# A change to a kernel

A Trainium2 kernel in Tile. Each change is traced through the code before it is run; then its result is given, and at the end why.

## The inputs

From the reference program:

~~~python
D_MODEL = 1024
BATCH = 1
SEQ = 1024
DEPTH = 1
HEAD_DIM = 64
Q_BLOCK = 128
EPS = 1e-6
NEG = -1e30
FORCE_SCORE = 1e4
SB_HEADS = 8
SB_W = SB_HEADS * HEAD_DIM
NSA_HEADS = 8
NSA_GROUPS = 2
NSA_HPG = NSA_HEADS // NSA_GROUPS
NSA_W = NSA_HEADS * HEAD_DIM
NSA_KV_W = NSA_GROUPS * HEAD_DIM
CMP_LEN = 32
CMP_STRIDE = 16
SEL_BLOCK = 64
SEL_TOPN = 4
WINDOW = 256
HGRN_HEADS = 4
HGRN_DK = 128
HGRN_DV = 128
HGRN_K_W = HGRN_HEADS * HGRN_DK
HGRN_V_W = HGRN_HEADS * HGRN_DV
HGRN_CHUNK = 64
N_BRANCH = 3
IN_SPLITS = (SB_W, SB_W, SB_W, NSA_W, 6 * NSA_KV_W, 3 * NSA_HEADS, HGRN_K_W, HGRN_K_W, HGRN_V_W, HGRN_V_W, N_BRANCH * D_MODEL)
IN_WIDTH = sum(IN_SPLITS)
PEER_HEADS = 8
PEER_NKEYS = 128
PEER_EXPERTS = PEER_NKEYS * PEER_NKEYS
PEER_TOPK = 16
PEER_QDIM = 128
PEER_TOK_CHUNK = 128
kernel_name = "hybrid_sb_nsa_hgrn2_peer"
_drawn_inputs = setup_inputs
def setup_inputs(seed: int = 0) -> dict:
    key = jax.random.key(seed)
    ks = jax.random.split(key, 20)
    f32 = jnp.float32
    nrm = lambda k, shape, s: jax.random.normal(k, shape, dtype=f32) * s
    L, D = DEPTH, D_MODEL
    return {
        "x": nrm(ks[0], (BATCH, SEQ, D), 1.0),
        "norm_mix": 1.0 + nrm(ks[1], (L, D), 0.02),
        "norm_ffn": 1.0 + nrm(ks[2], (L, D), 0.02),
        "w_in": nrm(ks[3], (L, D, IN_WIDTH), D ** -0.5),
        "nsa_w_cmp_k": nrm(ks[4], (L, CMP_LEN * HEAD_DIM, HEAD_DIM), (CMP_LEN * HEAD_DIM) ** -0.5),
        "nsa_w_cmp_v": nrm(ks[5], (L, CMP_LEN * HEAD_DIM, HEAD_DIM), (CMP_LEN * HEAD_DIM) ** -0.5),
        "nsa_cmp_pe": nrm(ks[6], (L, CMP_LEN, HEAD_DIM), 0.1),
        "hgrn_norm": 1.0 + nrm(ks[7], (L, HGRN_V_W), 0.02),
        "hgrn_lower_bounds": nrm(ks[8], (L, HGRN_K_W), 0.1),
        "w_branch_sb": nrm(ks[9], (L, SB_W, D), SB_W ** -0.5),
        "w_branch_nsa": nrm(ks[10], (L, NSA_W, D), NSA_W ** -0.5),
        "w_branch_hgrn": nrm(ks[11], (L, HGRN_V_W, D), HGRN_V_W ** -0.5),
        "w_out": nrm(ks[12], (L, D, D), 0.5 * D ** -0.5),
        "peer_w_q": nrm(ks[13], (L, D, PEER_HEADS * PEER_QDIM), D ** -0.5),
        "peer_sub_keys": nrm(ks[14], (L, 2, PEER_NKEYS, PEER_QDIM // 2), (PEER_QDIM // 2) ** -0.5),
        "peer_u": nrm(ks[15], (L, PEER_EXPERTS, D), D ** -0.5),
        "peer_v": nrm(ks[16], (L, PEER_EXPERTS, D), (PEER_HEADS * PEER_TOPK) ** -0.5),
        "norm_final": 1.0 + nrm(ks[17], (D,), 0.02),
    }
def setup_inputs(seed=0):
    import zlib
    import numpy as np
    out = dict(_drawn_inputs(seed))
    spreads = {}
    factors = {'norm_mix': 6.514,
     'norm_ffn': 64.0,
     'nsa_cmp_pe': 32.329,
     'hgrn_norm': 22.961,
     'norm_final': 8.267}
    for name, (base, spread) in spreads.items():
        noise = np.random.default_rng([zlib.crc32(name.encode()), seed]).standard_normal(out[name].shape)
        drawn = base * np.exp(spread * noise) if base else spread * noise
        out[name] = jnp.asarray(drawn.astype(out[name].dtype))
    for name, factor in factors.items():
        out[name] = (out[name] * factor).astype(out[name].dtype)
    return out
~~~

## The kernel

This version passes the check below. Parts that the changes do not touch are left out, as marked.

~~~python
# ... lines 1 to 3 stand in the diff
import numpy as np
import concourse.bacc as bacc
import concourse.bass as bass
import concourse.tile as tile
from concourse import mybir
from concourse._compat import with_exitstack
F32 = mybir.dt.float32
F16 = mybir.dt.float16
BF16 = mybir.dt.bfloat16
I32 = mybir.dt.int32
U32 = mybir.dt.uint32
U8 = mybir.dt.uint8
AF = mybir.ActivationFunctionType
ALU = mybir.AluOpType
AX = mybir.AxisListType
# ... lines 19 to 27 stand in the diff
NEGB = -(2.0 ** 100)
LOG_EXP = "natural_log_exp_and_others"
SW, SH, SH2, SM_ = 2.0 ** 9, 2.0 ** 6, 2.0 ** 3, 2.0 ** 3
SO = (2.0 ** 5, 2.0 ** 4, 2.0)
PS = 1.0 / (SW * SH)
EPS = 1e-6
SGT, SA = 2.0 ** 10, 2.0 ** 4
NEXP = 16384
TOPK = 16
SLOPES = [2.0 ** -(h + 1) for h in range(8)]
B_SBQ, B_SBK, B_SBV, B_NQ, B_NKV, B_NG = 0, 4, 8, 12, 16, 22
B_HQ, B_HF, B_HI, B_HG, B_MG, B_WO, B_PQ = 23, 27, 31, 35, 39, 63, 71
NBLK = 79
class Part:
    def __init__(self, i, t0, n):
        self.i, self.t0, self.n = i, t0, n
        self.nt, self.ti0 = n // 128, t0 // 128
        self.first, self.last = t0 == 0, t0 + n == T
PARTS = [Part(i, i * 256, 256) for i in range(4)]
DENSE = PARTS[1:3]
TD = DENSE[0].t0
class Traced(Exception):
    pass
class Pool:
    caps, held, given, made, slots, labels, low = {}, {}, {}, {}, {}, {}, set()
    def __init__(self, pool, name, bufs):
        self.pool, self.name, self.bufs = pool, name, bufs
    def tile(self, shape, dt, tag=None, name=None, bufs=None):
        kw = {} if tag is None else {"tag": tag}
        if bufs is not None:
            kw["bufs"] = bufs
        key = self.name, tag
        made = Pool.made.setdefault(key, [])
        if key in Pool.slots:
            kw = {"tag": f"{tag}.{Pool.slots[key][len(made)]}", "bufs": 1}
        t = self.pool.tile(shape, dt, name=name, **kw)
        tag = t.tensor.tag if hasattr(t, "tensor") else t.tag
        Pool.caps[tag] = kw.get("bufs") or self.bufs
        Pool.held[tag] = self.name
        Pool.given[key] = tag
        made.append(t.tensor.name if hasattr(t, "tensor") else t.name)
        return t
EARLY, LATE = ("per", "w2", "ps_z", "ps_tr", "ps_ov"), ("late", "ps_a")
WIN = 2 ** 13 / 2.4
SEM = {"DVE": 24.0, "ACT": 23.0, "POOL": 259.0, "SP": 17.0, "PE": 46.0}
# ... lines 73 to 78 left out
ENGINES = {mybir.EngineType.PE: "PE", mybir.EngineType.DVE: "DVE", mybir.EngineType.Activation: "ACT", mybir.EngineType.Pool: "POOL", mybir.EngineType.SP: "SP"}
def free_mask(ap, sz, known={}):
    key = (sz, *(tuple(x) for x in ap))
    if key not in known:
        m = (1 << max(1, sz // 2)) - 1
        for s, c in reversed(ap):
            if s and c > 1:
                st, blk, n, res, pos = max(1, abs(s) * sz // 2), m, 1, 0, 0
                while c:
                    if c & 1:
                        res |= blk << (pos * st)
# ... lines 90 to 92 left out
                m = res
        known[key] = m
    return known[key]
class Op:
    def __init__(self, ins, k):
        self.ins, self.k, self.name, self.eng, self.kind = ins, k, ins.name, ENGINES[ins.engine], type(ins).__name__
        self.dma = self.kind == "InstDMACopy"
        self.func = getattr(ins, "func", None)
        self.outs = [self.access(x) for x in ins.outs if getattr(x, "bass_ap", None) is not None]
        self.reads = [self.access(x) for x in ins.ins if getattr(x, "bass_ap", None) is not None]
        self.done, self.order = set(), set()
        self.rank = float(k)
        self.cost()
    def access(self, x):
        b = x.bass_ap
        t, sz, ap = b.tensor, mybir.dt.size(x.dtype), [list(y) for y in x.ap]
        dram = bass.MemoryType.DRAM in str(getattr(t, "space", bass.MemoryType.DRAM))
# ... lines 110 to 114 left out
    def cost(self):
# ... lines 116 to 118 left out
        psum = any(bass.MemoryType.PSUM in str(getattr(a[0], "space", "")) for a in acc)
        half = all(a[2] == 2 for a in acc)
        i = self.ins
        if self.dma:
            self.busy, self.lag = {"SP": 440.0 if self.reads[0][2] == 4 else 372.0, "ACT": 384.0, "POOL": 1325.0}[self.eng], 0.0
            o, r = self.outs[0], self.reads[0]
            if self.eng == "POOL":
# ... lines 126 to 132 left out
        elif self.eng == "PE":
            wide = self.reads[-1][1][-1][1] if not self.outs else self.outs[0][1][0][1]
            if self.reads[0][2] == 4:
                self.busy = 109.0 * n / 128 if i.is_transpose else max(117.0 if wide <= 64 else 223.0, 1.682 * n)
                if i.is_transpose:
                    self.busy = 109.0 if n >= 128 else 83.0
            else:
                self.busy = max(117.0 if "float16" in str(i.ins[0].dtype) and "bf" not in str(i.ins[0].dtype) else 80.0, 0.4235 * n) if n <= 128 else 0.4235 * n
            self.lag = self.busy + 177
        elif self.eng == "ACT":
            if self.kind == "InstLoadActFuncSet":
                self.busy, self.lag = 1290.0, 1290.0
            else:
                self.busy = (52.0 if psum else 98.0) + ((180.0 if n < 1024 else 92.0) if len(self.outs) > 1 else 0.0) + 0.832 * n
                self.lag = self.busy + 115
        elif self.eng == "DVE":
            fast = not psum and (half or (self.kind in ("InstMemset", "InstTensorCopy", "InstTensorScalarPtr") and sum(1 for a in self.reads if math.prod([c for _, c in a[1][1:]]) > 1) <= 1))
            self.busy = 68 + (0.521 if fast else 1.042) * n
            if self.kind in ("InstMatchReplace", "InstMaxIndex"):
                self.busy += 52 if n >= 128 else 40
            elif self.kind == "InstTensorScalarPtr" and n == 1024 and len(self.outs) == 1 and self.outs[0][2] == 4:
                self.busy += 60
            elif getattr(i, "is_tensor_tensor_scan", False):
                self.busy = 60 + 2.083 * n
            elif self.kind == "InstTensorTensor" and n in (120, 128) and acc[0][1][0][1] == 64:
                self.busy = 365.0
            elif self.kind == "InstTensorReduce" and n == 320:
                self.busy = 613.0
            self.lag = self.busy + 92
        else:
            self.busy, self.lag = 32 + 0.83 * n, 106 + 0.83 * n
    def run(self, a):
        r = 1
        for s, c in reversed(a[1] if a[3] else a[1][1:]):
            if s != r:
                break
            r *= c
        return r
def counted(instructions):
    return [i for i in instructions if type(i).__name__ not in ("BassTilePoolBoundary", "InstRegisterMove")]
def program(instructions, manual):
    ops = [Op(i, k) for k, i in enumerate(counted(instructions))]
    index = {o.name: o.k for o in ops}
    hist, users, first, last, seen = {}, {}, {}, {}, {}
    def hits(a, b):
        if a[0] == "G":
            return a[1] < b[2] and b[1] < a[2]
        return a[0] < b[1] and b[0] < a[1] and (a[2] & b[2]) != 0
    for o in ops:
        k, todo = o.k, []
        for a, w in [(a, True) for a in o.outs] + [(a, False) for a in o.reads]:
            t, ap, sz, dram, lo, p0, f0 = a
            if not hasattr(t, "tag"):
                continue
# ... lines 187 to 192 stand in the diff
        for t, box, w in todo:
            for b, j, wj in hist.setdefault(t.name, []):
                if (w or wj) and j != k and hits(b, box):
                    p = ops[j]
                    if p.eng == o.eng and not p.dma and (o.eng == "PE" or (w and not wj)):
                        o.order.add(j)
                    else:
                        o.done.add(j)
        for t, box, w in todo:
            h = hist[t.name]
            if w and box[0] != "G":
                h[:] = [x for x in h if x[1] == k or not (x[0][0] >= box[0] and x[0][1] <= box[1] and x[0][2] & ~box[2] == 0)]
            h.append((box, k, w))
            u = users.setdefault(t.name, [])
            if not u or u[-1] != k:
                u.append(k)
            if t.name not in first:
                first[t.name] = (k, t.tag)
            elif first[t.name][0] != k:
                o.order.add(first[t.name][0])
        outs, ins = {t.name for t, _, w in todo if w}, {t.name for t, _, w in todo if not w}
        for nm in outs | ins:
            if (nm, o.eng) in last:
                o.order.add(last[nm, o.eng])
        for nm in outs:
            o.order.update(seen.pop((nm, o.eng), ()))
            last[nm, o.eng] = k
        for nm in ins - outs:
            seen.setdefault((nm, o.eng), []).append(k)
        o.order.discard(k)
        o.tiles = outs | ins
    lead, follows = {}, {}
    for a, b in manual:
        if a in index and b in index:
            o, p = ops[index[a]], ops[index[b]]
            o.order.add(p.k)
            if o.eng == p.eng == "ACT" and p.func in (AF.Sigmoid, AF.Gelu) and (o.kind == "InstLoadActFuncSet" or o.func == AF.Sigmoid):
# ... lines 230 to 232 left out
                group = {h} | {m for m, x in lead.items() if x == h}
                ops[h].done |= o.done - group
    for o in ops:
        o.order -= o.done
    queues = {}
    for nm, (k, tag) in first.items():
        if tag in Pool.caps and Pool.held[tag] != "drm":
            queues.setdefault(tag, []).append(nm)
    return ops, users, {nm: f[0] for nm, f in first.items()}, queues, follows
def list_schedule(prog):
    ops, users, first, queues, follows = prog
    n = len(ops)
    E = ("DVE", "ACT", "POOL", "SP", "PE")
    wait = [0] * n
    after_done, after_start, allocs = [[] for _ in ops], [[] for _ in ops], [[] for _ in ops]
    for o in ops:
        wait[o.k] += len(o.done) + len(o.order)
        for j in o.done:
            after_done[j].append(o.k)
        for j in o.order:
            after_start[j].append(o.k)
    early, late = set(), []
    for tag, q in queues.items():
        for j, nm in enumerate(q):
            allocs[first[nm]].append((tag, j))
            if Pool.held[tag] in EARLY:
                early.update(users[nm])
            elif Pool.held[tag] in LATE:
                late.append(first[nm])
    for k in late:
        wait[k] += 1
    left = {nm: len(u) for nm, u in users.items()}
    tag_of = {nm: tag for tag, q in queues.items() for nm in q}
    slots = {tag: [(0.0, s) for s in range(Pool.caps[tag])] for tag in queues}
    slot_of, parked = {}, {tag: {} for tag in queues}
    nxt = {tag: 0 for tag in queues}
    emptied, early_left, early_end = {}, [len(early)], [0.0]
    ready_at, begun, ended = [0.0] * n, [None] * n, [None] * n
    pend, avail = {e: [] for e in E}, {e: [] for e in E}
    free, idle, lock = {e: 0.0 for e in E}, {e: True for e in E}, {e: None for e in E}
    order = {e: [] for e in E}
    events, now, table = [], [0.0], [0]
    state, busy = [1.0], {}
    def pace(w):
        while len(state) <= w:
            b = busy.get(len(state) - 1, 0.0) / WIN
            state.append((0.5 if b < COLD else 1.0) if state[-1] == 1.0 else (1.0 if b >= WARM else 0.5))
        return state[w]
    def work_end(t, d):
        while True:
            w = int((t + 1e-6) // WIN)
            f, end = pace(w), (w + 1) * WIN
            if (end - t) * f >= d:
                return t + d / f
            d, t = d - (end - t) * f, end
    def count_busy(a, b):
        while a < b - 1e-9:
            w = int((a + 1e-6) // WIN)
            x = min(b, (w + 1) * WIN)
            busy[w] = busy.get(w, 0.0) + x - a
            a = max(x, a + 1e-3)
    flows, clock = {"POOL": [], "SP": [], "ACT": []}, [0.0]
    def flow_next():
        act = [q for q in flows.values() if q and q[0][2] <= clock[0] + 1e-6]
        na = min([q[0][2] for q in flows.values() if q and q[0][2] > clock[0] + 1e-6], default=1e18)
        return min(clock[0] + min(q[0][0] for q in act) * len(act), na) if act else na
    def flow_to(t):
        while True:
            act = [q for q in flows.values() if q and q[0][2] <= clock[0] + 1e-6]
            na = min([q[0][2] for q in flows.values() if q and q[0][2] > clock[0] + 1e-6], default=1e18)
            if not act:
                if na <= t:
                    clock[0] = na
                    continue
# ... lines 307 to 318 left out
    def full(e):
        return len(lanes[e]) >= LANES and ended[lanes[e][-LANES]] is None
    def less(k, t):
        wait[k] -= 1
        ready_at[k] = max(ready_at[k], t)
        if not wait[k]:
            e = ops[k].eng
            heapq.heappush(pend[e], (ready_at[k], ops[k].rank, k))
            if idle[e]:
                heapq.heappush(events, (max(now[0], free[e]), 1, E.index(e)))
    tags = list(queues)
    def place(tag, j, t, e):
        if j == nxt[tag]:
            for f, s in sorted(slots[tag], reverse=True):
                if f + (SEM[e] if f else 0.0) <= t + 1e-6:
                    return f, s
        return None
    def take(k, t):
        got = []
        for tag, j in allocs[k]:
            p = place(tag, j, t, ops[k].eng)
            if p is None:
                soon = [f + SEM[ops[k].eng] for f, _ in slots[tag] if f + SEM[ops[k].eng] > t + 1e-6]
# ... lines 342 to 344 left out
            got.append((tag, j, p))
        for tag, j, p in got:
            slots[tag].remove(p)
            slot_of[queues[tag][j]] = p[1]
# ... lines 349 to 351 left out
    def wake(tag, t):
        k = parked[tag].pop(nxt[tag], None)
        if k is not None:
            e = ops[k].eng
            heapq.heappush(avail[e], (ops[k].rank, k))
            if idle[e]:
                heapq.heappush(events, (max(t, free[e]), 1, E.index(e)))
    def finish(k, t):
        ended[k] = t
        if ops[k].dma:
            for e in ("SP", "ACT", "POOL"):
                if idle[e]:
                    heapq.heappush(events, (max(now[0], free[e]) + SEM[e], 1, E.index(e)))
        for j in after_done[k]:
            less(j, t + SEM[ops[j].eng])
        for nm in ops[k].tiles:
            left[nm] -= 1
            emptied[nm] = max(emptied.get(nm, 0.0), t)
            if not left[nm] and nm in tag_of:
                tag = tag_of[nm]
                slots[tag].append((emptied[nm], slot_of[nm]))
                heapq.heappush(events, (t + min(SEM.values()), 2, tags.index(tag)))
        if k in early:
            early_left[0] -= 1
            early_end[0] = max(early_end[0], t)
            if not early_left[0]:
                for j in late:
                    less(j, early_end[0] + SEM[ops[j].eng])
    def issue(e, k, t):
        o = ops[k]
        dur, lag = o.busy, o.lag
        if e == "ACT":
            if o.kind == "InstLoadActFuncSet":
                if table[0] == 0:
                    dur = lag = 0.0
                table[0] = 0
            elif TABLE.get(o.func, table[0]) != table[0]:
                t += 1290
                table[0] = TABLE[o.func]
        begun[k] = t
        order[e].append(k)
        if e == "PE":
            end = work_end(t, dur)
            count_busy(t, end)
            free[e] = end
            finish(k, work_end(t, lag))
        else:
            free[e] = t + dur
            if o.dma:
                flow_to(t)
                lanes[e].append(k)
                flows[e].append([o.work, k, t + LAND[e]])
# ... lines 404 to 408 left out
    def turn(e, t):
        if t < free[e] - 1e-9:
            idle[e] = False
            heapq.heappush(events, (free[e], 1, E.index(e)))
            return
        while pend[e] and pend[e][0][0] <= t + 1e-9:
# ... lines 415 to 417 left out
        if k is not None:
            if (ops[k].rank, k) not in avail[e]:
# ... lines 420 to 423 left out
            avail[e].remove((ops[k].rank, k))
            heapq.heapify(avail[e])
            tag = take(k, t)
            if tag is not None:
# ... lines 428 to 430 left out
        else:
            held = []
            while avail[e]:
                p, k = heapq.heappop(avail[e])
                soon = [x for x in pend[e] if x[1] < p and x[0] <= t + HOLD * ops[k].busy] if HOLD and e in HOLDS and pend[e] and pend[e][0][0] <= t + HOLD * ops[k].busy else []
                if ops[k].dma and full(e):
                    held.append((p, k))
                elif soon:
# ... lines 439 to 442 left out
                    idle[e] = False
                    return
                else:
                    tag = take(k, t)
                    if tag is None:
                        break
                    parked[tag[0]][tag[1]] = k
                k = None
            for x in held:
                heapq.heappush(avail[e], x)
        if k is None:
            idle[e] = True
            if pend[e]:
                heapq.heappush(events, (pend[e][0][0], 1, E.index(e)))
            return
        issue(e, k, t)
        idle[e] = False
        heapq.heappush(events, (free[e], 1, E.index(e)))
    for k in range(n):
        if not wait[k]:
            heapq.heappush(pend[ops[k].eng], (0.0, ops[k].rank, k))
    for e in E:
        heapq.heappush(events, (0.0, 1, E.index(e)))
    while True:
        te, td = events[0][0] if events else 1e18, flow_next()
        if min(te, td) > 1e17:
            break
        if td <= te:
            flow_to(td)
            continue
        t, what, x = heapq.heappop(events)
        now[0] = max(now[0], t)
        if what == 2:
            wake(tags[x], t)
        elif what:
            turn(E[x], t)
        else:
# ... lines 480 to 485 stand in the diff
    V, S, G, P = nc.vector, nc.scalar, nc.gpsimd, nc.tensor
    cst = Pool(ctx.enter_context(tc.tile_pool(name="cst", bufs=1)), "cst", 1)
    sm = Pool(ctx.enter_context(tc.tile_pool(name="sm", bufs=2)), "sm", 2)
    hpl = Pool(ctx.enter_context(tc.tile_pool(name="hpl", bufs=1)), "hpl", 1)
    gat = Pool(ctx.enter_context(tc.tile_pool(name="gat", bufs=1)), "gat", 1)
    drm = Pool(ctx.enter_context(tc.tile_pool(name="drm", bufs=1, space=bass.MemoryType.DRAM)), "drm", 1)
    htp = Pool(ctx.enter_context(tc.tile_pool(name="htp", bufs=2)), "htp", 2)
    wpl = Pool(ctx.enter_context(tc.tile_pool(name="wpl", bufs=2)), "wpl", 2)
    w4 = Pool(ctx.enter_context(tc.tile_pool(name="w4", bufs=4)), "w4", 4)
    wk = Pool(ctx.enter_context(tc.tile_pool(name="wk", bufs=1)), "wk", 1)
    ps_mm = Pool(ctx.enter_context(tc.tile_pool(name="ps_mm", bufs=2, space=PSUM)), "ps_mm", 2)
    mix = ExitStack()
    per = Pool(mix.enter_context(tc.tile_pool(name="per", bufs=1)), "per", 1)
# ... lines 499 to 505 stand in the diff
        i = ins.ins if hasattr(ins, "ins") else ins
        manual.append((i.name, next(j.name for j in reversed(nc.cur_bb.bb.instructions) if j is not i and j.engine == i.engine)))
    def log_exp():
        i = S.preload_act_table_set(LOG_EXP)
        if len(nc.cur_bb.bb.instructions) > 40:
            keep(i)
    def load(t, src):
        nc.sync.dma_start(t, src)
        return t
    def W4(name, shape=(128, 1024), dt=F32):
        return w4.tile(list(shape), dt, tag="w4", name=name)
    def W2(name, shape=(128, 512), dt=F32, tag="at", bufs=AT):
        return (wk if tag in ("at", "pre", "sg") else w2).tile(list(shape), dt, tag=tag, name=name, bufs=bufs)
    def PT(shape, name):
        if mixing[0]:
            return ps_tr.tile(list(shape), F32, tag="tr", name=name)
        return ps_mm.tile(list(shape), F32, tag="mm", name=name)
    def PRE(name, pt):
        return W2(name, (128, pt.n), tag="pre", bufs=3)
    def WT(name, pt, c, shape=(128, 1024), dt=F32):
        return wk.tile(list(shape), dt, tag=f"o{c}", name=name, bufs=1) if pt.last else W4(name, shape, dt)
    def SM(name, shape, dt=F32, bufs=None):
        return sm.tile(list(shape), dt, tag="sm" + name.split("_")[0], name=name, bufs=bufs)
    log_exp()
    first_x = [load(W4(f"x_0_{tl}"), a["x"][tl * 128:(tl + 1) * 128, :]) for tl in range(PARTS[0].nt)]
    first_g = load(W4("gm0"), a["norm_mix"].to_broadcast([128, D]))
    packed = load(cst.tile([128, 273], F32, name="packed"), a["c_packed"])
    ident, rowv, iota16 = packed[:, 0:128], packed[:, 128:129], packed[:, 129:145]
    forced = packed[:, 145:273].rearrange("p (a b) -> p a b", a=8)
    small = load(cst.tile([128, 40], F32, name="small"), a["small"])
    peT, hnorm, hlb = small[:, 0:32], small[:, 32:36], small[:, 36:40]
    identb = cst.tile([128, 128], BF16, name="identb")
    V.tensor_copy(identb, ident)
    ones = cst.tile([128, 128], F32, name="ones")
    G.memset(ones, 1.0)
    zero1 = cst.tile([128, 1], F32, name="zero1")
    G.memset(zero1, 0.0)
# ... lines 543 to 605 left out
    def split(hi, lo, src, scale):
        S.activation(hi, src, AF.Copy, scale=scale)
        V.scalar_tensor_tensor(lo, in0=src, scalar=scale, in1=hi, op0=ALU.mult, op1=ALU.subtract)
# ... lines 609 to 626 left out
    def load_w(blk, name, pt, br=False):
        nk = 4 if br else 8
        w = wpl.tile([128, 2, nk, 128], F16, tag="wp", name=f"w_{name}", bufs=WB)
        key = (br, blk)
        if pt.first:
            raw = gat.tile([128, nk, 128], F32, tag="rows", name=f"wr_{name}", bufs=RB)
            nc.sync.dma_start(raw, (a["wbr"] if br else a["wblk"])[blk])
            split(w[:, 0], w[:, 1], raw, SW)
            d_w[key] = dram(f"dw{int(br)}_{blk}", (128, 2, nk, 128), F16)
            nc.sync.dma_start(d_w[key], w)
        else:
            nc.sync.dma_start(w, d_w[key])
# ... lines 639 to 663 left out
    def norm_rows(xt, gname, nm, ht=None):
        ht = W4(f"ht_{nm}") if ht is None else ht
# ... lines 666 to 685 left out
    class Piece:
        def __init__(self, fn, after=-10, before=1 << 30, deps=(), vector=False):
            self.fn, self.after, self.before, self.deps, self.done, self.vector = fn, after, before, list(deps), False, vector
            self.label = None
        def ready(self, t):
            return self.after <= t - 4 and all(d.done or d.ready(t) for d in self.deps)
        def emit(self, t):
            if not self.done:
                for d in self.deps:
                    d.emit(t)
                assert self.after <= t - 4
                self.done = True
                n = len(nc.cur_bb.bb.instructions)
                self.fn()
                if self.label:
                    for ins in nc.cur_bb.bb.instructions[n:]:
                        Pool.labels[ins.name] = self.label
    def norm_pieces(pt):
        nm = f"n{pt.i}"
# ... lines 705 to 720 left out
        if pt.first:
            return [both] + [lambda tl=tl, kk=kk: norm_cols(ht[tl], *hTs[pt.i], tl, kk, SH, f"{nm}_{tl}") for tl in range(pt.nt) for kk in range(2)]
        fns = []
        for tl in range(pt.nt):
            fns.append(lambda tl=tl: rows(tl))
            fns += [lambda tl=tl, kk=kk: norm_cols(ht[tl], *hTs[pt.i], tl, kk, SH, f"{nm}_{tl}") for kk in range(2)]
        return fns
    def sb_pieces(p, pt, st):
        nm = f"sb{p}_{pt.i}"
        o0, o1 = T - pt.t0 - pt.n, T - pt.t0
        def keep(t, d):
            if not pt.first:
                nc.sync.dma_start(t[:, o1:T], d[:, o1:T])
            if not pt.last:
# ... lines 735 to 754 left out
    def sb_items(p, pt, st):
        nm = f"sb{p}_{pt.i}"
        res = []
        def chunk(tl, hh, c0, c1, W):
# ... lines 759 to 786 left out
            def values():
                if tl == 0 and hh == 0 and c0 == 0:
                    st["ov"] = ps_ov.tile([128, 4, 128], F32, tag="ov", name=f"ov_{nm}")
                for c in range(0, n, 128):
                    vb = r0 + c0 + c
                    P.matmul(st["ov"][:, tl, b:b + 64], x["aT"][:, c:c + 128], st["v"][:, vb + b:vb + b + 64], start=(c0 + c == 0), stop=(c0 + c == W - 128))
            return [logits, weights, turned, values]
        for tl in range(pt.nt):
            W = 128 * (pt.ti0 + tl + 1)
            for hh in range(2):
                for c0 in range(0, W, 512):
                    res.append(chunk(tl, hh, c0, min(W, c0 + 512), W))
# ... lines 799 to 805 left out
        res.append([None, None, out, out2])
        return res
    def nsa_kv_pieces(pt, st):
        t0, n = pt.t0, pt.n
        nm = f"ns{pt.i}"
        np_ = n // 16
        c0, c1 = 0 if pt.first else t0 // 16 - 1, (t0 + n) // 16 - 1
# ... lines 813 to 828 left out
        def pieces(which):
# ... lines 830 to 840 left out
            if pt.first:
# ... lines 842 to 847 left out
            if not pt.last:
# ... lines 849 to 876 left out
    def nsa_items(g, tl, pt, st, kv):
# ... lines 878 to 908 left out
        def c_select():
            imp = SM(f"imp_{tn}", [128, 16])
            s1 = x["s1"]
            win = bass.AP(tensor=s1.tensor, offset=s1.offset, ap=[list(s1.ap[0]), [4, 16], [1, 5], [64, 4]])
# ... lines 913 to 931 left out
        def c_values():
            ovc = ps_ov.tile([128, 4, 64], F32, tag="ov", name=f"ovc_{tn}")
# ... lines 934 to 937 left out
        res = [[c_logits, c_norm, c_turn, c_values], [None, c_select, None, None], None, [None, None, None, c_rows]]
        sums = {}
        def head(br, i):
            lo = max(0, ti - 2) if br == 2 else 0
            W = (ti - lo + 1) * 128
# ... lines 943 to 948 left out
            def logits():
# ... lines 950 to 954 left out
                for c, (c0, c1) in enumerate(cs):
# ... lines 956 to 964 left out
                    else:
                        last = c1 == W
                        P.matmul(zv, qh[:, i, ts], ksel[0:81, g, c0:c1], start=True, stop=not last)
                        if last:
# ... lines 969 to 972 left out
                    y["e"].append(e)
# ... lines 974 to 978 left out
            def turned():
                y["eT"] = []
                for (c0, c1), e in zip(cs, y["e"]):
# ... lines 982 to 987 left out
                    y["eT"].append(eT)
            def values():
                if i == 0:
                    sums["ob"] = ps_ov.tile([128, 4, 64], F32, tag="ov", name=f"ob_{bn}")
                ob = sums["ob"]
                for (c0, c1), eT in zip(cs, y["eT"]):
                    for c in range(c0, c1, 128):
                        P.matmul(ob[:, i, :], eT[:, c - c0:c - c0 + 128], vt[:, (lo + c // 128) % vt.shape[1], g * 64:(g + 1) * 64], start=(c == 0), stop=(c == W - 128))
                if i < 3:
                    return
                zz = sums[br]
                rz = SM(f"rz_{bn}", [128, 4])
                if nz == 1:
                    V.reciprocal(rz, zz[:, :, 0])
                else:
                    V.tensor_reduce(rz, zz, axis=AX.X, op=ALU.add)
                    V.reciprocal(rz, rz)
                V.tensor_tensor(rz, rz, kv["gts"][:, tl, :].rearrange("p (h c) -> p h c", c=3)[:, 4 * g:4 * g + 4, br], op=ALU.mult)
                t = W2(f"ob_{bn}")[:, 0:256].rearrange("p (h d) -> p h d", h=4)
                V.tensor_tensor(t, ob, rz.unsqueeze(2).to_broadcast([128, 4, 64]), op=ALU.mult)
                V.tensor_tensor(oa(), oa(), t, op=ALU.add)
            return [logits, weights, turned, values]
        res[2] = head(2, 0)
        for br, i in ((2, 1), (2, 2), (2, 3), (1, 0), (1, 1), (1, 2), (1, 3)):
            res.append(head(br, i))
        if tl == pt.nt - 1:
# ... lines 1014 to 1019 left out
            res.append([None, None, None, lambda: (out(0), out(1))])
        return res
    def hg_pieces(h, pt, st):
        nm = f"hg{h}_{pt.i}"
# ... lines 1024 to 1038 left out
    def hg_items(h, pt, st):
        nm = f"hg{h}_{pt.i}"
# ... lines 1041 to 1072 left out
        def level(lv):
# ... lines 1074 to 1084 left out
            def products():
                raw = st["raw"]
                kq = bass.AP(tensor=raw.tensor, offset=raw.offset, ap=[list(raw.ap[0]), [2 * w, ns], [n + w, 2], [1, w]])
# ... lines 1088 to 1114 left out
        def state():
            b, q, iv = x["b"], st["raw"][:, 1], st["iv"]
            x["ov"] = ov = ps_ov.tile([128, TH], F32, tag="ov", name=f"ov_{nm}")[:, 0:n]
# ... lines 1118 to 1134 left out
            V.tensor_tensor(sq, sq, x["ov"], op=ALU.mult)
# ... lines 1136 to 1146 left out
    def sigmoids(hg, mg, ng):
# ... lines 1148 to 1152 left out
        if ng:
            work.append((ng["gts"], ng["gts"]))
        if mg:
            work.append((mg[0]["mg"], mg[0]["mg"]))
# ... lines 1157 to 1164 left out
    def tail_pieces(pt):
# ... lines 1166 to 1180 left out
        def wo(j):
            if j == 0:
                both = htp.tile([128, pt.nt, D], F32, tag="hT", name=f"x2_{pt.i}") if pt.last else None
                st["x2"] = [load(both[:, tl] if pt.last else W4(f"x2_{pt.i}_{tl}"), a["x"][pt.t0 + tl * 128:pt.t0 + (tl + 1) * 128, :]) for tl in range(pt.nt)]
# ... lines 1185 to 1207 left out
        rest.append(lambda: wo2(7))
# ... lines 1209 to 1239 left out
    def route(pt, tile_no, ts_, ti_, gate):
        nm = f"rt{tile_no}"
        fa, fb, ua = W2(f"fa_{nm}"), W2(f"fb_{nm}"), W2(f"ua_{nm}", dt=U32)
        best = fa[:, 0:128].rearrange("p (h k) -> p h k", h=8)
# ... lines 1244 to 1249 left out
        for h0 in (0, 4):
# ... lines 1251 to 1255 left out
            four = [(cand[:, h - h0, :], best[:, h, :], pos[:, h, :]) for h in range(h0, h0 + 4)]
# ... lines 1257 to 1268 left out
        V.tensor_tensor(mb, best, best[:, :, 0:1].to_broadcast([128, 8, 16]), op=ALU.subtract)
# ... lines 1270 to 1306 left out
    def rows(name):
        return gat.tile([128, D], F32, tag="rows", name=name, bufs=RB)
    taken = [0, None]
    def late_rows(name):
        j = taken[0] % (RB + 6)
        taken[0] += 1
        j -= RB - 1
# ... lines 1314 to 1322 left out
    def ring_rows(name):
        if not ring:
            ring.append(per.tile([128, 2, D], F32, tag="stage", name="xrows"))
        j = turn_[0] % (RB + 1) - RB + 1
        turn_[0] += 1
        return rows(name) if j < 0 else ring[0][:, j]
    def branch_rows(name):
        j = turn_[1] % (RB + 2) - RB + 1
# ... lines 1331 to 1340 left out
    def account():
        ins = nc.cur_bb.bb.instructions
        for i in ins[seen[0]:]:
            if i.engine == mybir.EngineType.DVE:
                load_["DVE"] += 0.06 + max([math.prod([x[1] for x in o.ap[1:]]) for o in [*i.outs, *i.ins] if len(getattr(o, "ap", ())) > 1] or [0]) / 960.0
            elif i.engine == mybir.EngineType.PE:
# ... lines 1347 to 1349 left out
    def gather_tile(ti):
# ... lines 1351 to 1356 left out
        for c in range(128):
            ur = home(ti, False, c)(f"u{ti}_{c}")
            G.indirect_dma_start(out=ur, out_offset=None, in_=a["peer_u"], in_offset=bass.IndirectOffsetOnAxis(ap=idx[:, c:c + 1], axis=0))
            gathered.append(V.scalar_tensor_tensor(ur, in0=ur, scalar=1.0, in1=h2, op0=ALU.mult, op1=ALU.mult, accum_out=hpre[:, c:c + 1]))
# ... lines 1361 to 1366 left out
        for c in range(128):
            vr = home(ti, True, c)(f"v{ti}_{c}")
            G.indirect_dma_start(out=vr, out_offset=None, in_=a["peer_v"], in_offset=bass.IndirectOffsetOnAxis(ap=idx[:, c:c + 1], axis=0))
            gathered.append(V.scalar_tensor_tensor(acc, in0=vr, scalar=act[:, c:c + 1], in1=acc, op0=ALU.mult, op1=ALU.add))
# ... lines 1371 to 1403 left out
    NI = 128
# ... lines 1405 to 1425 left out
    items, start, end = [], {}, {}
    state = {}
    def put(key, its):
        start[key] = len(items)
        items.extend(its)
        end[key] = len(items) - 1
# ... lines 1432 to 1442 left out
    def chain(fns, after=-100, before=1 << 30, deps=(), vector=False, to=None):
        res = []
        for fn in fns:
            p = Piece(fn, after, before, list(deps) + res[-1:], vector)
            res.append(p)
        (pieces if to is None else to).extend(res)
        return res
    def at(pt, r, kind, table, other=-10):
        i = pt.i * 4 + r
        return table.get((i // 4, i % 4, kind), other)
    N = len(items)
    later = gather_tile(1)
    norms, gates, rests, routed = {}, {}, {}, {}
    for pt in PARTS:
# ... lines 1457 to 1459 left out
        kv = chain(nsa_kv_pieces(pt, state[i, "kv"]), at(pt, -1, "ns", end), start[i, 0, "ns"], here)
        for r in range(4):
            hg, ns, sb = (state[i, r, k] for k in ("hg", "ns", "sb"))
            if r in (0, 2):
                chain(nsa_q_pieces(r // 2, pt, ns), at(pt, r - 1, "ns", end), start[i, r, "ns"], here)
            sbp = sb_pieces(r, pt, sb)
            chain(sbp[1:2], at(pt, r - 2, "sb", end), start[i, r, "sb"], here)
            chain(sbp[0:1] + sbp[2:], at(pt, r - 1, "sb", end), start[i, r, "sb"], here)
            ripe = lambda d: max(d, start[i, 2, "hg"] + 4) if r == 3 and i > 1 else d
            p = chain(hg_pieces(r, pt, hg), ripe(at(pt, r - 2, "hg", end)), start[i, r, "hg"], here)
# ... lines 1470 to 1473 left out
            elif i:
# ... lines 1475 to 1478 left out
            if ng is not None:
# ... lines 1480 to 1484 left out
        gates["p", i] = chain(gate_pieces(3, pt, gates[i]), at(pt, 3, "hg", start), N if pt.last else start[i + 1, 0, "hg"], here)
        if pt.last:
# ... lines 1487 to 1491 left out
    def place_tail(pt):
# ... lines 1493 to 1496 left out
        dl = lambda j: 1 << 30 if pt.last else start[(nxt,) + DL[j]]
        to = ending if pt.last else None
        m = chain(merges, N - 1 if pt.last else start[nxt, 0, "hg"] - 1, dl(0), gates["s", i], to=to)
# ... lines 1500 to 1526 left out
    todo = sorted(pieces, key=lambda p: p.before)
# ... lines 1528 to 1530 left out
    while t < N + 3 or todo:
# ... lines 1532 to 1535 left out
        todo = [p for p in todo if not p.done]
        if t == 0:
            later_constants()
        for s_, k in ((c, t - c) for c in (0, 1, 3, 2)):
            if 0 <= k < N and items[k][s_]:
                items[k][s_]()
        account()
        stepped[0] = t
        for e, rate in (("DVE", RDVE), ("PE", RPE if t < N else REND)):
# ... lines 1545 to 1550 left out
            if e == "PE" and t >= N + 3:
                left = sum(p.vector for p in todo if not p.done)
# ... lines 1553 to 1556 left out
            while load_[e] < due[e]:
                p = next((p for p in todo if not p.done and p.vector == (e == "DVE") and all(d.done for d in p.deps) and p.ready(t + 1)), None) if t < N or not n else None
                if p is None:
# ... lines 1560 to 1563 left out
        todo = [p for p in todo if not p.done]
        if routed[0].done and not ring:
# ... lines 1566 to 1569 left out
            Pool.low.update(i.name for i in nc.cur_bb.bb.instructions[n:])
# ... lines 1571 to 1577 left out
    def gemm1(i):
# ... lines 1579 to 1581 left out
        u = wpl.tile([128, 2, 8, 128], F16, tag="wp", name=f"us{i}", bufs=WB)
# ... lines 1583 to 1587 left out
    order = list(range(NI))
    ges = {}
    for k in range(LEAD):
        ges[order[k]] = gemm1(order[k])
    mix.close()
    late = Pool(ctx.enter_context(tc.tile_pool(name="late", bufs=1)), "late", 1)
    ps_a = Pool(ctx.enter_context(tc.tile_pool(name="ps_a", bufs=1, space=PSUM)), "ps_a", 1)
    accs = [ps_a.tile([128, 512], F32, name=f"acc{i}") for i in range(6)]
    acc7 = late.tile([128, 2, 512], F32, name="acc7")
# ... lines 1597 to 1602 left out
    for k, i in enumerate(order):
        if k + LEAD < NI:
            ges[order[k + LEAD]] = gemm1(order[k + LEAD])
        raw = load(late.tile([128, D], F32, tag="vraw", name=f"vraw{i}", bufs=2), a["peer_v"][i * 128:(i + 1) * 128, :])
        v = late.tile([128, 2, D], F16, tag="v", name=f"vs{i}", bufs=6)
        split(v[:, 0], v[:, 1], raw, SW)
        if i // 8 not in gts:
            gts[i // 8] = []
            for c in (0, 16):
                gt = late.tile([128, 16, 8, 16], F32, tag="gt", name=f"gt{i}_{c}", bufs=3)
                nc.sync.dma_start(gt, d_G[i // 8, :, c:c + 16])
                gts[i // 8].append(gt)
# ... lines 1615 to 1618 left out
        ac = late.tile([128, 2, TH], F16, tag="ac", name=f"ac{i}", bufs=5)
        split(ac[:, 0], ac[:, 1], ge, 1.0)
        group.append((ac, v))
# ... lines 1622 to 1630 left out
                part = W2(f"p7_{i}_{u}")
                S.activation(part, ps, AF.Copy)
                V.tensor_tensor(acc7[:, d0], acc7[:, d0], part, op=ALU.add)
                if d0:
                    group = []
            gemm2(accs[u], u // 2, u % 2, ac, v, k == 0, k == NI - 1)
        if k + LEAD >= NI:
            ys.append(load(W4(f"yd{len(ys)}"), d_x2[DENSE[0].ti0 + len(ys)]))
            if k == NI - 1:
                ys.append(load(W4("yd3"), d_x2[DENSE[0].ti0 + 3]))
                gfd = load(late.tile([128, D], F32, tag="v", name="gfd", bufs=6), a["norm_final"].to_broadcast([128, D]))
        while ending and gone < (k + 1) * TP:
            ending.pop(0).emit(1 << 20)
            gone += 1
    dense_to = nc.cur_bb.bb.instructions[-1].name
    log_exp()
    for t in range(4):
        y = ys[t]
        for dh in range(2):
            yv = y[:, dh * 512:(dh + 1) * 512]
            V.scalar_tensor_tensor(yv, in0=(accs[t * 2 + dh] if t < 3 else acc7[:, dh]), scalar=1.0 / (SW * SA), in1=yv, op0=ALU.mult, op1=ALU.add)
        r = rms_scale(y, f"find{t}", late.tile([128, D], F32, tag="vraw", name=f"sqd{t}", bufs=2))
        V.scalar_tensor_tensor(y, in0=y, scalar=r, in1=gfd, op0=ALU.mult, op1=ALU.mult)
        nc.sync.dma_start(out[TD + t * 128:TD + (t + 1) * 128, :], y)
    for pt in PARTS:
        if pt not in DENSE:
            for tl in range(pt.nt):
                if pt.ti0 + tl:
                    for _ in later if pt.ti0 + tl == 1 else gather_tile(pt.ti0 + tl):
                        pass
    if not plan:
        prog = program(nc.cur_bb.bb.instructions, manual)
        ops = prog[0]
        index = {o.name: o.k for o in ops}
        d0, d1 = index[dense_from], index[dense_to]
        for o in ops:
            if o.name in Pool.low:
                o.rank += len(ops)
# ... lines 1669 to 1675 stand in the diff
    for ks in plan["order"].values():
        for j, k in zip(ks, ks[1:]):
            tc.add_manual_dep(ops[k], ops[j].name, mybir.DependencyInfo(mybir.DependencyClass.NoSync, mybir.DependencyReason.DATA), reason="order")
def trunk(tc: tile.TileContext, a: dict, out: bass.AP):
    nc = bacc.Bacc("TRN2", target_bir_lowering=False, num_devices=1)
    dry = {n: nc.dram_tensor(f"in_{n}_dram", [c for c in x.tensor.shape], x.tensor.dtype, kind="ExternalInput").ap() for n, x in a.items()}
    plan = {}
    Pool.slots = {}
    Pool.labels.clear()
    Pool.low = set()
    Pool.made.clear()
    try:
        with tile.TileContext(nc, schedule_with_timeline_sim=True) as t:
            work(t, dry, nc.dram_tensor("out_0_dram", [c for c in out.tensor.shape], F32, kind="ExternalOutput").ap(), plan)
    except Traced:
        pass
    Pool.slots = {key: [plan["slots"].get(nm, 0) for nm in made] for key, made in Pool.made.items() if key[1] is not None and Pool.held[Pool.given[key]] != "drm" and Pool.caps[Pool.given[key]] > 1}
    Pool.made.clear()
    work(tc, a, out, plan)
def _constants():
    c = {}
    f = np.float32
    packed = {"ident": np.eye(128, dtype=f)}
    lv = np.zeros((128, 7, 64), f)
    s, t = np.meshgrid(np.arange(128), np.arange(128), indexing="ij")
    for l in range(7):
        late = ((np.arange(128) >> l) & 1) == 1
        lv[:, l, :] = (((s >> (l + 1)) == (t >> (l + 1))) & (((s >> l) & 1) == 0))[:, late]
    c["c_lvmask"] = lv
    c["c_iota"] = np.arange(128, dtype=f)[None]
    packed["iota16"] = np.broadcast_to(np.arange(16, dtype=f), (128, 16))
    tt = np.arange(T)
    b = np.zeros((17, 136), f)
    b[0:16, 0:128] = 64 * np.arange(16)[:, None] - np.arange(128)[None]
    b[0:16, 128:136] = -128 * np.arange(8)[None]
    b[16, 0:128] = 1
    c["c_base"] = b
    kb = np.zeros((17, T), f)
# ... lines 1714 to 1731 left out
def _layout(inp):
# ... lines 1733 to 1735 left out
    for o, n in ((0, 512), (512, 512), (1024, 512), (1536, 512), (2048, 768), (2816, 24), (2840, 512), (3352, 512), (3864, 512), (4376, 512), (4888, 3072)):
# ... lines 1737 to 1739 left out
        cols.append(x)
# ... lines 1741 to 1763 left out
def kernel(**inputs):
    import concourse.bacc as _bacc
    from concourse.bass_utils import run_bass_kernel_spmd as _run
    nc = _bacc.Bacc("TRN2", target_bir_lowering=False, num_devices=1)
    arrays, args = {}, {}
    for name, v in {**_layout(inputs), **_constants()}.items():
# ... lines 1770 to 1776 left out
~~~

## The check

Each version is built for the chip and then run in the instruction-level simulator with its race detector on. The run must end, and the outputs must be finite and agree with the reference within bounds. A version can fail by a data race, a semaphore race, a deadlock, NaN or inf, wrong values, a read of memory that it has not written, or a refusal by the build. The simulator fills memory that was never written with NaN and refuses most reads of bytes that still belong to an earlier tile. Tile gives a tile its slot at its first write; tiles of one tag take their slots in the order in which the code first writes them, while other ready work may be reordered; a deadlock over slots is found when the kernel is built. The race detector takes semaphore waits and drains, with what follows from them, as order. Queue order serves between TensorE's matmuls and transposes, except in the row-tile case below; on another engine it does not order a compute instruction's write after an earlier compute instruction's read, whatever the distance. It also counts as data races, when nothing orders them, two engines on one PSUM bank and 32-partition quadrant, reads included; two matmuls from different row tiles of one tiling mode into one bank and quadrant; and two Pool instructions in which different Q7 cores both read or both write the same 16 partitions, the cores being counted from each operand's start partition. A wait on an engine's compute instruction covers its earlier compute instructions. Most reads of SBUF or PSUM bytes last written under another tensor's name are refused, padding included.

## Change 1, to the kernel above

~~~diff
--- before.py
+++ after.py
@@ -1,3 +1,4 @@
+import bisect
 import heapq
 import math
 from contextlib import ExitStack
@@ -19,9 +20,10 @@
 PSUM = bass.MemoryType.PSUM
 RPE, RDVE, REND, PD = 3.5, 3.0, 5.0, 1.2
 ROW0 = 500
+PASSES = 12
 TP, LEAD = 3, 3
 EVERY = 2
-RB, WB, AT, ZB, TB = 5, 4, 8, 2, 3
+RB, WB, AT, ZB, TB, OB = 5, 4, 8, 2, 3, 1
 T = 1024
 D = 1024
 TH = 512
@@ -187,6 +189,8 @@
             if t.name.startswith("d_G"):
                 c = lo // 128 % 32
                 box = ("G", c, c + 1 if any(s == 128 * 32 * 128 and n > 1 for s, n in ap) else c + 16)
+            elif bass.MemoryType.PSUM in str(getattr(t, "space", "")):
+                box = (0, 128, 1)
             else:
                 box = (p0, p0 + ap[0][1], free_mask(ap[1:], sz) << (f0 * sz // 2))
             todo.append((t, box, w))
@@ -480,6 +484,40 @@
             finish(x, t)
     assert all(b is not None for b in begun), "the order does not close"
     return order, begun, ended, slot_of
+def late_ranks(prog, res):
+    ops, users, first, queues, _ = prog
+    order, begun, ended, slot_of = res
+    end = max(ended)
+    after, dur = [[] for _ in ops], [0.0] * len(ops)
+    for o in ops:
+        for j in o.done:
+            after[j].append((o.k, ended[j] - begun[j] + SEM[o.eng]))
+        for j in o.order:
+            after[j].append((o.k, 0.0))
+    for tag, q in queues.items():
+        last = {}
+        for nm in sorted(q, key=lambda nm: begun[first[nm]]):
+            s, f = slot_of[nm], first[nm]
+            for u in users[last[s]] if s in last else ():
+                after[u].append((f, min(ended[u] - begun[u] + SEM[ops[f].eng], max(0.0, begun[f] - begun[u]))))
+            last[s] = nm
+    for ks in order.values():
+        for j, k in zip(ks, ks[1:] + [None]):
+            dur[j] = ops[j].busy if k is None else min(ops[j].busy, begun[k] - begun[j])
+    gaps, late = {e: [(0.0, end + 1e5)] for e in order}, [0.0] * len(ops)
+    for i in sorted(range(len(ops)), key=lambda i: (-begun[i], -i)):
+        hi = min([end - ended[i] + begun[i]] + [late[j] - g for j, g in after[i]])
+        free, d = gaps[ops[i].eng], dur[i]
+        p = bisect.bisect_right(free, (hi, 1e18)) - 1
+        while p >= 0 and min(hi, free[p][1] - d) < free[p][0] - 1e-9:
+            p -= 1
+        if p < 0:
+            late[i] = begun[i]
+            continue
+        a, b = free[p]
+        late[i] = x = min(hi, b - d)
+        free[p:p + 1] = [(u, v) for u, v in ((a, x), (x + d, b)) if v - u > 1.0]
+    return late
 @with_exitstack
 def work(ctx: ExitStack, tc: tile.TileContext, a: dict, out: bass.AP, plan: dict):
     nc = tc.nc
@@ -499,7 +537,7 @@
     w2 = Pool(mix.enter_context(tc.tile_pool(name="w2", bufs=1)), "w2", 1)
     ps_z = Pool(mix.enter_context(tc.tile_pool(name="ps_z", bufs=ZB, space=PSUM)), "ps_z", ZB)
     ps_tr = Pool(mix.enter_context(tc.tile_pool(name="ps_tr", bufs=TB, space=PSUM)), "ps_tr", TB)
-    ps_ov = mix.enter_context(tc.tile_pool(name="ps_ov", bufs=6 - ZB - TB, space=PSUM))
+    ps_ov = Pool(mix.enter_context(tc.tile_pool(name="ps_ov", bufs=OB, space=PSUM)), "ps_ov", OB)
     mixing = [True]
     manual = []
     def keep(ins):
@@ -1669,7 +1707,13 @@
         for r, i in enumerate(gathered):
             if r >= ROW0:
                 ops[index[i.ins.name if hasattr(i, "ins") else i.name]].rank = d0 + (d1 - d0) * (r - ROW0) / (len(gathered) - ROW0)
-        res = list_schedule(prog)
+        res = best = list_schedule(prog)
+        for _ in range(PASSES):
+            for o, r in zip(ops, late_ranks(prog, res)):
+                o.rank = r
+            res = list_schedule(prog)
+            best = min(best, res, key=lambda r: max(r[2]))
+        res = best
         plan["order"], plan["slots"] = res[0], res[3]
         raise Traced
     ops = counted(nc.cur_bb.bb.instructions)
~~~

### Trace

1. Hunks in order.
   - `import bisect` is added.
   - `PASSES = 12` and `OB = 1` are added.
   - `program` gains a branch that gives every PSUM access the box `(0, 128, 1)`.
   - `late_ranks` is new host code over the op list; it emits no instruction.
   - `ps_ov` is wrapped in `Pool` with `bufs=OB`, tag `ov`.
   - The single `list_schedule(prog)` becomes one run plus 12 re-ranked runs, and the shortest is kept for `plan["order"]` and `plan["slots"]`.
   - No instruction, operand, shape or semaphore is added to the kernel. Only the per-engine order and slot choice can change.

2. PSUM space. Before: `6 - ZB - TB` = 6 - 2 - 3 = 1 buffer for `ov`. After: `OB` = 1. With `ps_mm` 2, `ps_z` 2 and `ps_tr` 3 the total is 8 banks, the number per partition that the Trainium skill states in "PSUM — Partial Sum Buffer". The largest printed `ov` tile is `[128, 4, 128]` F32, 2048 bytes, one bank. After `mix.close()`, `ps_mm` 2 and six `acc` tiles make 8. Space closes.

3. Does the wrapper accept the calls? The printed calls have the form `ps_ov.tile([..], F32, tag="ov", name=...)`, matching `tile(self, shape, dt, tag=None, name=None, bufs=None)`. In `state()` the result is sliced with `[:, 0:n]`, and the wrapper returns `t` itself. No printed line uses another method of `ps_ov`. Other calls may stand in lines left out.

4. Bookkeeping for `ov`. `Pool.caps[tag] = 1` and `Pool.held[tag] = "ps_ov"`. `program` therefore puts every `ov` tile in `queues`. Before, the raw pool never entered `Pool.caps`, so the model did not see this slot. For the second trace, `Pool.slots` takes only keys with `Pool.caps[...] > 1`; `ov` has 1, so its tag stays `ov`, with no index into a slot list. This matches a real one-slot pool.

5. `EARLY` already names `ps_ov`. Now `early.update(users[nm])` includes the users of `ov`, and each first write of a `late` or `ps_a` tile waits for them. Could an early op depend on a late one? The `done` and `order` edges built in the printed loop of `program` come from already traced ops. `ov` tiles belong to the mixing pools, whose scope ends at `mix.close()`, and `accs` are created afterwards. No backward edge follows; the model matches the bank handover better than before.

6. Can one `ov` slot block the list scheduler? Take the sb items. Stages run in the order `(0, 1, 3, 2)`. For a last chunk at item k-1, `values` runs at t = k+2 in stage 3. The closing item `[None, None, out, out2]` at k runs `out` at t = k+2 in stage 2, thus after the values, and `out2` at t = k+3. A next item k+1 reaches stage 3 at t = k+4. The old `ov` tile's uses are traced before the next first write there.

7. The nsa items: `c_values` at item 0 writes `ovc`, and head (2,0) at item 2 writes `ob`, three stages later. Whether `c_rows` at item 3 still reads `ovc` is left out. Even then a reader not depending on `ob` can run first, because `take` parks the allocating op and the engine goes on. For heads 0 to 3, `sums["ob"]` is made at i == 0 and read at i == 3 by `V.tensor_tensor(t, ob, ...)`; the next branch starts one item later. The single real slot existed before with the same trace, so this adds no new buffer demand.

8. The PSUM box. `hits` compares `0 < 128`, `0 < 128` and `1 & 1`, so any two accesses of one PSUM tile meet if one writes. A write prunes the earlier entries, since the box covers itself. Does that lose a needed edge? Before pruning, the writer took an edge to each meeting entry. For two PE ops that edge is `order`, a start edge; the Trainium skill states under "TensorE: Matmul & The Clock Gate" that MATMULs start and complete in program order, so a later reader waiting for the last matmul covers its predecessors. All new edges point from earlier to later trace positions, so no cycle among them.

9. Read beside read on one PSUM tile is not modelled, `(w or wj)` being required. Is a bank conflict then possible? The model decides only queue order and slot choice. The semaphores are derived by the framework, which serialises two engines on one bank of a tensor. The printed `split` also has DVE read `hi` that ACT writes, so its two reads of `src` are ordered by data. A cycle would need a framework edge absent from the model and crossed by the new order; the printed code shows no such pair.

10. `late_ranks`, types. `users, first, queues, _ = prog` unpacks the five values `program` returns; `first` maps a name to k, used as `begun[first[nm]]`. `res` is `order, begun, ended, slot_of`, as returned. `SEM[o.eng]` has keys DVE, ACT, POOL, SP, PE. Each queued name has a `slot_of` entry, because its first op took it.

11. `late_ranks`, loop. The last op has begun largest, `hi = end - ended + begun`, and gap `(0, end + 1e5)`. `bisect_right(free, (hi, 1e18)) - 1` gives the last gap starting at or before `hi`. The slice assignment keeps the pieces sorted. In the middle, a filled gap moves p down. With p < 0, `late[i] = begun[i]`. An empty `free` gives p = -1, the same path. Ties in `begun` use `-i`, so a later-traced successor is done first. No index error arises.

12. Re-running. `o.rank = r` changes only between runs, and heap entries are rebuilt. `wait`, `slots`, `left`, `flows` and `state` are created inside `list_schedule`. Whether the omitted lines consume `follows` is not printed. Ranks are priorities only: `wait[k]` and `place` with `j == nxt[tag]` still enforce dependencies and first writes in code order. Could a new rank trap slots until `the order does not close` fires? Consider the earliest unfinished op in trace order: its predecessors are done and earlier tiles already have slots. Where earlier tiles are dead by then, it can take one. Rank does not enter that argument.

13. The result. `min(best, res, key=lambda r: max(r[2]))` compares `ended`; `best` stays a complete tuple, and `order` and `slots` come from the same run. The slots, looked up by the names of the first trace, match the second trace by position in each tag, as the same code runs. Slot tags `tag.s` with `bufs` 1 receive tiles in trace order, since allocation follows `nxt`.

14. Weighing. Values cannot change through a mere reorder, as the framework keeps data dependencies and no instruction changed. The riskiest item is the newly packed order meeting an unmodelled wait, which would be a deadlock at build. The change reduces that risk by modelling the `ov` slot and whole PSUM tiles: `box = (0, 128, 1)` closes the riskiest overlap. A pass is forecast, with a deadlock as the remaining possibility.

Verdict before the run: it passes the check (chance of passing: 77 in 100).

### Result

The version passed the check. It also gave the right result on a Trainium2 chip.

## Why change 1 passed

A near version deadlocked:

~~~text
DeadlockException: Deadlock detected!
Tile w_mg0_6_1_10788 (needed by I-10789, InstDMACopy from kernel.py::674) is waiting for a slot of tag 'wp.0' of pool 'wpl' (bufs=1); all of that tag's slots are held by w_r2_hg0_2_10394.
Tile ob_ns1g1t0b2h0_10439 (needed by I-10440, InstMatmult from kernel.py::1031) is waiting for a slot of tag 'ov' of pool 'ps_ov' (bufs=1); all of that tag's slots are held by ovc_ns1g1t0_10390.
Tile sel_ns2g0t0_12288 (needed by I-12289, InstMemset from kernel.py::956) is waiting for a slot of tag 'smsel.1' of pool 'sm' (bufs=1); all of that tag's slots are held by sel_ns1g1t0_10284.
[cut]
~~~

From that version to this one:

~~~diff
--- before.py
+++ after.py
@@ -24,5 +24,5 @@
 TP, LEAD = 3, 3
 EVERY = 2
-RB, WB, AT, ZB, TB = 5, 4, 8, 2, 3
+RB, WB, AT, ZB, TB, OB = 5, 4, 8, 2, 3, 1
 T = 1024
 D = 1024
@@ -190,4 +190,6 @@
                 c = lo // 128 % 32
                 box = ("G", c, c + 1 if any(s == 128 * 32 * 128 and n > 1 for s, n in ap) else c + 16)
+            elif bass.MemoryType.PSUM in str(getattr(t, "space", "")):
+                box = (0, 128, 1)
             else:
                 box = (p0, p0 + ap[0][1], free_mask(ap[1:], sz) << (f0 * sz // 2))
@@ -536,5 +538,5 @@
     ps_z = Pool(mix.enter_context(tc.tile_pool(name="ps_z", bufs=ZB, space=PSUM)), "ps_z", ZB)
     ps_tr = Pool(mix.enter_context(tc.tile_pool(name="ps_tr", bufs=TB, space=PSUM)), "ps_tr", TB)
-    ps_ov = mix.enter_context(tc.tile_pool(name="ps_ov", bufs=6 - ZB - TB, space=PSUM))
+    ps_ov = Pool(mix.enter_context(tc.tile_pool(name="ps_ov", bufs=OB, space=PSUM)), "ps_ov", OB)
     mixing = [True]
     manual = []
~~~

The riskiest point is the one-bank `ov` tag. The plan becomes a fixed queue order through `tc.add_manual_dep`, while Tile still makes a tile's first write wait for its slot. An order made without knowing the slot can put that write ahead of work needed to free it.

`ps_ov = Pool(..., "ps_ov", OB)` records `ov` in `Pool.caps` and `Pool.held`. Then `queues` contains it, and `take` starts the first write of `ob` only after every recorded user of `ovc` has finished. `OB` is 1, the same value as 6 - 2 - 3; the cure is not more space.

In the near version the raw pool was invisible to `list_schedule`. Its message shows the result: `ob_ns1g1t0b2h0_10439`, needed by I-10440 (InstMatmult), waits for `ov`, held by `ovc_ns1g1t0_10390`. The blocked release is not named; likely a reader of `ovc`, or something before it, stood behind a planned wait. The `wp.0` and `smsel.1` lines are likely further parts of the same jam.

`box = (0, 128, 1)` also brings the model nearer to Tile's bank-level dependencies. The two edits were not run apart.

The starting kernel also had a raw one-buffer `ps_ov`. Its single pass mostly ranked by trace order (`float(k)`), which likely kept `ob` behind the uses of `ovc`; re-ranking by `late_ranks` removed that.

The trace in hindsight. Steps 4 and 14 decided it: step 4 says the old model "did not see this slot", and step 14 names the unmodelled wait as the deadlock risk. The near version's message confirms that risk on `ov`. Step 14's claim that `box = (0, 128, 1)` "closes the riskiest overlap" is not borne out: the printed message names slots, not an overlap, and the box was not run apart.

Step 7 is false in "three stages later": `c_values` is at item 0 and `head(2, 0)` at item 2, both in stage 3, so they run two steps apart. Whether `c_rows` reads `ovc` rested on left-out lines. Step 12's closure argument was conditional ("Where earlier tiles are dead by then"); the pass settles that the plan closed here. The pass also settles step 9's doubt about read-read edges for this order, not for others.

To carry over. When a change re-ranks a precomputed queue order that is then imposed on Tile, check that every slot-limited tag, even a one-buffer PSUM tag, is in the scheduler's own slot model, and that its PSUM dependencies are no finer than Tile's.
